# A change to a kernel

A Trainium2 kernel in Tile. Each change is traced through the code before it is run; then its result is given, and at the end why.

## The inputs

From the reference program:

~~~python
D_MODEL = 1024
BATCH = 1
SEQ = 1024
DEPTH = 1
N_RET_HEADS = 4
RET_QK_DIM = 128
RET_V_DIM = 2 * RET_QK_DIM
RET_QK_W = N_RET_HEADS * RET_QK_DIM
RET_V_W = N_RET_HEADS * RET_V_DIM
CHUNK = 128
ROPE_BASE = 10000.0
POOL_WINDOWS = (2, 4, 8, 16)
POOL_GROUPS = len(POOL_WINDOWS)
POOL_GROUP_DIM = 128
POOL_W = POOL_GROUPS * POOL_GROUP_DIM
D_FF = 4 * D_MODEL
IN_COLS = 2 * RET_QK_W + 2 * RET_V_W + POOL_W + 2 * D_MODEL
EPS = 1e-6
kernel_name = "hybrid_retention_pool_gated_block"
_drawn_inputs = setup_inputs
def setup_inputs(seed: int = 0) -> dict:
    key = jax.random.key(seed)
    ks = jax.random.split(key, 16)
    L = DEPTH
    f32 = jnp.float32
    def nrm(k, shape, fan_in):
        return jax.random.normal(k, shape, f32) * (fan_in ** -0.5)
    def gain(k, shape):
        return 1.0 + 0.02 * jax.random.normal(k, shape, f32)
    return {
        "x": jax.random.normal(ks[0], (BATCH, SEQ, D_MODEL), f32),
        "ln_mix": gain(ks[1], (L, D_MODEL)),
        "w_in": nrm(ks[2], (L, D_MODEL, IN_COLS), D_MODEL),
        "b_gate": 0.02 * jax.random.normal(ks[3], (L, 2 * D_MODEL), f32),
        "gn_gain": gain(ks[4], (L, RET_V_W)),
        "w_ret_up": nrm(ks[5], (L, RET_V_W, D_MODEL), RET_V_W),
        "pool_w": nrm(ks[6], (L, POOL_GROUPS, POOL_GROUP_DIM, POOL_GROUP_DIM), POOL_GROUP_DIM),
        "pool_scale": gain(ks[7], (L, POOL_W)),
        "w_pool_up": nrm(ks[8], (L, POOL_W, D_MODEL), POOL_W),
        "w_o": nrm(ks[9], (L, D_MODEL, D_MODEL), D_MODEL),
        "ln_mlp": gain(ks[10], (L, D_MODEL)),
        "w_up": nrm(ks[11], (L, D_MODEL, D_FF), D_MODEL),
        "w_down": nrm(ks[12], (L, D_FF, D_MODEL), D_FF),
        "ln_final": gain(ks[13], (D_MODEL,)),
    }
def setup_inputs(seed=0):
    import zlib
    import numpy as np
    out = dict(_drawn_inputs(seed))
    spreads = {}
    factors = {'ln_mix': 3.295,
     'b_gate': 8.0,
     'gn_gain': 30.74,
     'pool_scale': 23.947,
     'ln_mlp': 12.996,
     'ln_final': 7.477}
    for name, (base, spread) in spreads.items():
        noise = np.random.default_rng([zlib.crc32(name.encode()), seed]).standard_normal(out[name].shape)
        drawn = base * np.exp(spread * noise) if base else spread * noise
        out[name] = __import__('jax').numpy.asarray(drawn.astype(out[name].dtype))
    for name, factor in factors.items():
        out[name] = (out[name] * factor).astype(out[name].dtype)
    return out
~~~

## The kernel

This version passes the check below.

~~~python
from contextlib import ExitStack
import numpy as np
import concourse.bass as bass
import concourse.tile as tile
from concourse import mybir
from concourse._compat import with_exitstack
from concourse.masks import make_identity
F32 = mybir.dt.float32
F32R = mybir.dt.float32r
AF = mybir.ActivationFunctionType
ALU = mybir.AluOpType
PSUM = bass.MemoryType.PSUM
P = 128
D = 1024
S = 1024
KT = D // P
TT = S // P
HALF = 512
NH = 4
DK = 128
DV = 256
CH = 128
WINDOWS = (2, 4, 8, 16)
DFF = 4096
NF = DFF // P
NJ = NF // 2
NLAST = 4
BUILD = ((0,), (1,), (2, 3), ())
BESIDE = {
    1: ("pool", 0), 3: ("pool", 1), 4: ("ret", 0), 5: ("pool", 2),
    6: ("ret", 1), 7: ("pool", 3), 8: ("ret", 2), 9: ("ret", 3),
}
EPS = 1e-6
GAMMA = [1.0 - 2.0 ** (-5.0 - h) for h in range(NH)]
V_LNM, V_GNG, V_BG, V_PSC, V_LNL, V_LNF, V_N = 0, 8, 16, 32, 36, 44, 52
@with_exitstack
def block_kernel(ctx: ExitStack, tc: tile.TileContext, a: dict, out: bass.AP):
    nc = tc.nc
    ctx.enter_context(nc.allow_low_precision("float32 operands are carried as exact pairs"))
    consts = ctx.enter_context(tc.tile_pool(name="consts", bufs=1))
    apool = ctx.enter_context(tc.tile_pool(name="apool", bufs=1))
    wpool = ctx.enter_context(tc.tile_pool(name="wpool", bufs=4))
    rpool = ctx.enter_context(tc.tile_pool(name="rpool", bufs=2))
    stat = ctx.enter_context(tc.tile_pool(name="stat", bufs=2))
    pmm = ctx.enter_context(tc.tile_pool(name="pmm", bufs=5, space=PSUM))
    paux = ctx.enter_context(tc.tile_pool(name="paux", bufs=3, space=PSUM))
    nc.scalar.preload_act_table_set("sigmoid_and_others")
    idle = apool.tile([P, HALF], mybir.dt.bfloat16, tag="a", name="idle", bufs=5)
    nc.vector.memset(idle, 0.0)
    awake = pmm.tile([P, HALF], F32, tag="mm", name="awake")
    for i in range(12):
        nc.tensor.matmul(awake, idle[:, :P], idle, start=True, stop=True)
    ident = consts.tile([P, P], F32, name="ident")
    make_identity(nc, ident)
    ones = consts.tile([P, 2], F32, name="ones")
    nc.gpsimd.memset(ones, 1.0)
    nhalf = consts.tile([P, 4], F32, name="nhalf")
    nc.gpsimd.memset(nhalf, -0.5)
    vec = consts.tile([P, V_N], F32, name="vec")
    decays = consts.tile([P, 3, NH], F32, name="decays")
    mask = consts.tile([P, NH, CH], F32, tag="mask", name="mask")
    corr = consts.tile([P, 4, 16], F32, name="corr")
    BUFS = {"h": 16, "r": 16, "a": 5, "e": 4}
    def a_tile(tag, name, dtype=F32, shape=(P, S)):
        return apool.tile(list(shape), dtype, tag=tag, name=name, bufs=BUFS[tag])
    def pair_tile(tag, name):
        return a_tile(tag, name, F32R, (P, 2, HALF))
    def mm_bank(name):
        return pmm.tile([P, HALF], F32, tag="mm", name=name)
    def aux_bank(name):
        return paux.tile([P, HALF], F32, tag="aux", name=name)
    def w_tile(name, dtype=F32R):
        return wpool.tile([P, 2 * S], dtype, tag="w", name=name)
    def load_raw(src, name):
        raw = rpool.tile([P, S], F32, tag="raw", name=f"raw_{name}")
        nc.sync.dma_start(raw, src)
        return raw
    def split_weights(raw, hi, lo, on_vector=False):
        if on_vector:
            nc.vector.tensor_copy(hi, raw)
        else:
            nc.scalar.activation(hi, raw, AF.Copy)
        nc.vector.tensor_tensor(lo, raw, hi.bitcast(F32), ALU.subtract)
    def load_split(src, hi, lo, name):
        split_weights(load_raw(src, name), hi, lo)
    def load_piece(src, name, cols=P, raw=None, on_vector=False):
        w = w_tile(name)
        raw = raw if raw is not None else load_raw(src, name)
        split_weights(raw, w[:, :S], w[:, S:], on_vector)
        return w.rearrange("p (s k j) -> p s k j", s=2, j=cols)
    def load_wide(src, name, raws=None):
        whi, wlo = w_tile(name + "_hi"), w_tile(name + "_lo")
        for i in range(2):
            sl = slice(i * S, (i + 1) * S)
            raw = raws[i] if raws else load_raw(src[i], f"{name}_{i}")
            split_weights(raw, whi[:, sl], wlo[:, sl])
        return [w.rearrange("p (k j) -> p k j", j=256) for w in (whi, wlo)]
    PASSES = ((0, 0), (0, 1), (1, 0))
    def product(ps, nk, stationary, moving):
        n = nk * len(PASSES)
        i = 0
        for k in range(nk):
            for sa, sb in PASSES:
                nc.tensor.matmul(
                    ps, stationary(k, sa), moving(k, sb), start=i == 0, stop=i == n - 1
                )
                i += 1
    def feature_major(ps, w, x, half, nk=KT, j0=0):
        product(
            ps, nk,
            lambda k, s: w[:, s, k, j0 : j0 + P],
            lambda k, s: x[k][half][:, s, :],
        )
    def split_pair(dst, src):
        nc.scalar.activation(dst[:, 0, :], src, AF.Copy)
        nc.vector.tensor_tensor(dst[:, 1, :], src, dst[:, 0, :].bitcast(F32), ALU.subtract)
    def split_scaled(dst, ps, scale):
        nc.scalar.activation(dst[:, 0, :], ps, AF.Copy, scale=scale)
        nc.vector.scalar_tensor_tensor(
            dst[:, 1, :], ps, scale, dst[:, 0, :].bitcast(F32), ALU.mult, ALU.subtract
        )
    def rstd_of(ssq, name, n):
        tag = f"rstd_{name}" if name[0] == "a" else "rstd"
        rstd = stat.tile([P, n], F32, tag=tag, name=f"rstd_{name}")
        if name[0] == "z":
            nc.scalar.activation(rstd, ssq, AF.Copy, scale=1.0 / D, bias=EPS)
        else:
            nc.vector.tensor_scalar(rstd, ssq, 1.0 / D, EPS, ALU.mult, ALU.add)
        nc.gpsimd.tensor_tensor(rstd, rstd, nhalf[:, :n], ALU.pow)
        return rstd
    def spread(rstd, n, name):
        ps = aux_bank(f"spread_{name}")
        for t in range(n):
            nc.tensor.transpose(
                ps[:, t * P : (t + 1) * P], rstd[:, t : t + 1].to_broadcast([P, P]), ident
            )
        return ps[:, : n * P]
    def token_rstd(sums, name):
        n = sums[0].shape[1] // P
        ps = aux_bank(f"sums_{name}")
        for t in range(n):
            for i, part in enumerate(sums):
                nc.tensor.matmul(
                    ps[:, t : t + 1], part[:, t * P : (t + 1) * P], ones[:, :1],
                    start=i == 0, stop=i == len(sums) - 1,
                )
        return spread(rstd_of(ps[:, :n], name, n), n, name)
    dram = ctx.enter_context(tc.tile_pool(name="dram", bufs=1, space=bass.MemoryType.DRAM))
    def dram_tile(name, shape):
        return dram.tile(list(shape), F32, name=name)
    def pair_dram(name, n):
        return dram_tile(name, (n, P, 2, HALF))
    def store_pair(dst, t):
        nc.gpsimd.dma_start(dst, t.bitcast(F32))
    def load_pair(t, src):
        nc.sync.dma_start(t.bitcast(F32), src)
    B11, B21, B22, T1, T2, T3, T4 = range(7)
    def seven(name, src, moving, done, late=False, after=None, tags="a"):
        raw = w_tile(f"raw_{name}", F32)
        nc.sync.dma_start(raw, src)
        raw = raw.rearrange("p (b j) -> p b j", b=4)
        a11, a12, a22, a21 = (raw[:, i, :] for i in range(4))
        tmp = w_tile(f"tmp_{name}", F32).rearrange("p (b j) -> p b j", b=4)
        p1, u2, u4, s3 = (tmp[:, i, :] for i in range(4))
        s1, s2, s4 = a21, a11, a12
        ws = {}
        def stationary(x, src, *adds):
            for dst, u, v in adds:
                nc.vector.tensor_tensor(dst, u, v, ALU.add)
            ws[x] = pair_tile(tags[len(ws) % len(tags)], f"w{x}_{name}")
            split_pair(ws[x], src)
        def mult(ps, x, ks=range(4), start=True):
            for k in ks:
                for n, (sa, sb) in enumerate(PASSES):
                    nc.tensor.matmul(
                        ps, ws[x][:, sa, k * P : (k + 1) * P], moving[x][k][:, sb, :],
                        start=start and k == 0 and n == 0, stop=k == 3 and n == 2,
                        skip_group_check=not start,
                    )
        X, Y = mm_bank(f"ps_X{name}"), aux_bank(f"ps_Y{name}")
        Z, V = mm_bank(f"ps_Z{name}"), mm_bank(f"ps_V{name}")
        groups = {
            B11: (X, (a11,)),
            T2: (Y, (s2, (s3, a11, a21), (s1, a21, a22), (s2, s1, a11))),
            T1: (Z, (s1,)),
            T3: (V, (s3,)),
        }
        rest = range(4)
        if late:
            rest = (3,)
            for x, (ps, made) in groups.items():
                stationary(x, *made)
                mult(ps, x, range(3))
        def opening(x):
            ps, made = groups[x]
            if not late:
                stationary(x, *made)
            mult(ps, x, rest)
        def closing(ps, x, *made):
            stationary(x, *made)
            mult(ps, x, start=False)
        opening(B11)
        nc.scalar.activation(p1, X, AF.Copy)
        opening(T2)
        nc.vector.tensor_tensor(u2, p1, Y, ALU.subtract)
        closing(X, B21, a12)
        done(0, 0, X)
        if after:
            after()
        opening(T1)
        nc.vector.tensor_tensor(u4, u2, Z, ALU.add)
        opening(T3)
        done(1, 1, V, u4)
        closing(Z, B22, s4, (s4, a12, s2))
        done(0, 1, Z, u2)
        closing(V, T4, a22)
        done(1, 0, V, u2)
    def moving_blocks(lo, hi):
        l0, l1 = lo[:, :HALF], lo[:, HALF:]
        h0, h1 = hi[:, :HALF], hi[:, HALF:]
        yield B11, l0
        nc.vector.tensor_tensor(l0, l0, l1, ALU.subtract)
        yield T1, l0
        nc.vector.tensor_tensor(l1, h1, l1, ALU.subtract)
        yield T3, l1
        yield B22, h1
        nc.vector.tensor_tensor(h1, h1, l0, ALU.add)
        yield T2, h1
        yield B21, h0
        nc.vector.tensor_tensor(h0, h1, h0, ALU.subtract)
        yield T4, h0
    xT = a["xT"].rearrange("(k p) t -> p k t", p=P)
    hT = [[None, None] for _ in range(KT)]
    nc.scalar.dma_start(vec, a["vec"])
    raw_q = rpool.tile([P, S], F32, tag="raw", name="raw_w_qT0")
    xt = [[None] * (KT // 2) for _ in range(2)]
    def load_xT(half, pairs=range(KT // 2)):
        for kp in pairs:
            xt[half][kp] = a_tile("r", f"xT{half}_{kp}", shape=(P, 2, HALF))
            nc.sync.dma_start(
                xt[half][kp], xT[:, 2 * kp : 2 * kp + 2, half * HALF : (half + 1) * HALF]
            )
    xs = []
    def load_x(half):
        for t in range(4 * half, 4 * half + 4):
            xs.append(a_tile("r", f"x_{t}"))
            nc.sync.dma_start(xs[t], a["x"][t * P : (t + 1) * P, :])
    xt[0][0] = a_tile("r", "xT0_0", shape=(P, 2, HALF))
    nc.sync.dma_start(raw_q[:, :HALF], a["w_fm"][0][:, :HALF])
    nc.scalar.dma_start(xt[0][0][:, 0, :], xT[:, 0, :HALF])
    nc.sync.dma_start(xt[0][0][:, 1, :], xT[:, 1, :HALF])
    load_xT(0, (1,))
    nc.sync.dma_start(raw_q[:, HALF:], a["w_fm"][0][:, HALF:])
    raw_k = load_raw(a["w_fm"][4], "w_kT0")
    load_xT(0, (2, 3))
    load_xT(1)
    R1 = a_tile("a", "R1")
    load_x(0)
    cosT, sinT = a_tile("r", "cosT"), a_tile("r", "sinT")
    nc.sync.dma_start(cosT, a["cosT"])
    nc.sync.dma_start(sinT, a["sinT"])
    raw_q1 = load_raw(a["w_fm"][1], "w_qT1")
    load_x(1)
    raw_v = [load_raw(a["w_v"][0][0], "w_v0_0")]
    raw_v.append(load_raw(a["w_v"][0][1], "w_v0_1"))
    for t, name in ((mask, "mask"), (decays, "decays"), (corr, "corr")):
        nc.sync.dma_start(t, a[name])
    def gained_half(half, ks=range(KT)):
        for k in ks:
            hT[k][half] = pair_tile("h", f"hT{k}_{half}")
            split_scaled(
                hT[k][half], xt[half][k // 2][:, k % 2, :], vec[:, V_LNM + k : V_LNM + k + 1]
            )
    w_q = w_tile("w_qT0").rearrange("p (s n) -> p s n", s=2)
    for sl in (slice(0, HALF), slice(HALF, S)):
        split_weights(raw_q[:, sl], w_q[:, 0, sl], w_q[:, 1, sl], on_vector=True)
        if sl.start == 0:
            gained_half(0, range(4))
    w_first = {"qT0": w_q.rearrange("p s (k j) -> p s k j", j=P)}
    w_first["kT0"] = load_piece(None, "w_kT0", raw=raw_k)
    gained_half(0, range(4, KT))
    gained_half(1)
    w_first["qT1"] = load_piece(None, "w_qT1", raw=raw_q1)
    rstd1 = []
    for half in range(2):
        sl = slice(half * HALF, (half + 1) * HALF)
        ssq = stat.tile([P, 4], F32, tag="ssq", name=f"ssq_a{half}")
        for t in range(4):
            xh = xs[half * 4 + t]
            nc.scalar.activation(xh, xh, AF.Square, accum_out=ssq[:, t : t + 1])
        rstd1.append(rstd_of(ssq, f"a{half}", 4))
        nc.vector.tensor_copy(R1[:, sl], spread(rstd1[half], 4, f"a{half}"))
        nc.vector.tensor_tensor(cosT[:, sl], cosT[:, sl], R1[:, sl], ALU.mult)
        nc.vector.tensor_tensor(sinT[:, sl], sinT[:, sl], R1[:, sl], ALU.mult)
    def rotary(*wanted):
        ws, dsts = {}, {}
        for col, name in wanted:
            w = w_first.pop(name, None)
            ws[name] = w if w is not None else load_piece(a["w_fm"][col], f"w_{name}")
            dsts[name] = a_tile("r", name)
        order = [(name, half) for half in range(2) for _, name in wanted]
        for name, half in order:
            dst = dsts[name]
            sl = slice(half * HALF, (half + 1) * HALF)
            ps = mm_bank(f"ps_{name}_{half}")
            feature_major(ps, ws[name], hT, half)
            tmp = a_tile("r", f"rot_{name}_{half}", shape=(P, HALF))
            nc.vector.tensor_tensor(dst[:, sl], ps, cosT[:, sl], ALU.mult)
            nc.vector.tensor_tensor(tmp[64:, :], ps[:64, :], sinT[:64, sl], ALU.mult)
            nc.vector.tensor_tensor(tmp[:64, :], ps[64:, :], sinT[64:, sl], ALU.mult)
            nc.vector.tensor_tensor(dst[:, sl], dst[:, sl], tmp, ALU.add)
        return [dsts[name] for _, name in wanted]
    def values(h):
        w = load_wide(a["w_v"][h], f"w_v{h}", raw_v if h == 0 else None)
        v = []
        for pr in range(TT // 2):
            vt = a_tile("r", f"v{h}_{pr}", F32R, (P, 2, 2, DV))
            ps = mm_bank(f"ps_v{h}_{pr}")
            half = pr // 2
            for i in range(2):
                c0 = (pr % 2 * 2 + i) * P
                product(
                    ps[:, i * DV : (i + 1) * DV], KT,
                    lambda k, s: hT[k][half][:, s, c0 : c0 + P],
                    lambda k, s: w[s][:, k, :],
                )
            for i in range(2):
                t = pr % 2 * 2 + i
                split_scaled(
                    vt[:, :, i, :], ps[:, i * DV : (i + 1) * DV], rstd1[half][:, t : t + 1]
                )
            v.append(vt)
        return v
    def exact(ps, lhs, rhs, start=True, stop=True):
        for n, (sa, sb) in enumerate(PASSES):
            nc.tensor.matmul(
                ps, lhs(sa), rhs(sb), start=start and n == 0, stop=stop and n == len(PASSES) - 1
            )
    retn_dram = dram_tile("retn_dram", (KT, P, S))
    def retain(h, qT, kT, v):
        kz, scm = [], []
        for half in range(2):
            ps = aux_bank(f"ps_kt{h}_{half}")
            for t in range(4):
                c = half * 4 + t
                nc.tensor.transpose(
                    ps[:, t * CH : (t + 1) * CH], kT[:, c * CH : (c + 1) * CH], ident
                )
            kz.append(pair_tile("r", f"kz{h}_{half}"))
            split_scaled(kz[half], ps, decays[:, 0, h : h + 1])
            ps = aux_bank(f"ps_s{h}_{half}")
            for t in range(4):
                c = half * 4 + t
                sl = slice(c * CH, (c + 1) * CH)
                nc.tensor.matmul(
                    ps[:, t * CH : (t + 1) * CH], kT[:, sl], qT[:, sl], start=True, stop=True
                )
            pc = ps.rearrange("p (c i) -> p c i", i=CH)
            nc.vector.tensor_tensor(
                pc, pc, mask[:, h : h + 1, :].to_broadcast([P, 4, CH]), ALU.mult
            )
            scm.append(pair_tile("r", f"scm{h}_{half}"))
            split_pair(scm[half], ps)
        def chunk(pairs, c):
            return lambda s: pairs[c // 4][:, s, c % 4 * CH : (c % 4 + 1) * CH]
        def v_of(c):
            return lambda s: v[c // 2][:, s, c % 2, :]
        qp = [pair_tile("r", f"qp{h}_{i}") for i in range(2)]
        for i in range(2):
            split_pair(qp[i], qT[:, i * HALF : (i + 1) * HALF])
        st = a_tile("r", f"st{h}", shape=(P, 4, DV))
        sp = []
        decay = float(GAMMA[h] ** CH)
        for pr in range(4):
            ps = aux_bank(f"ps_kv{h}_{pr}")
            sp.append(a_tile("r", f"sp{h}_{pr}", F32R, (P, 2, 2, DV)))
            for c in range(pr * 2, min(pr * 2 + 2, TT - 1)):
                i = c % 2
                pc = ps[:, i * DV : (i + 1) * DV]
                exact(pc, chunk(kz, c), v_of(c))
                new = st[:, c % 4, :]
                if c == 0:
                    nc.vector.tensor_copy(new, pc)
                else:
                    nc.vector.scalar_tensor_tensor(
                        new, st[:, (c - 1) % 4, :], decay, pc, ALU.mult, ALU.add
                    )
                split_pair(sp[pr][:, :, i, :], new)
        def st_of(c):
            return lambda s: sp[(c - 1) // 2][:, s, (c - 1) % 2, :]
        rn = []
        for half in range(2):
            rt = a_tile("a", f"rn{h}_{half}", shape=(P, 4, DV))
            bst = stat.tile([P, 4, 6], F32, tag="bst", name=f"bst{h}_{half}", bufs=2)
            mv = stat.tile([P, 4, 2], F32, tag="mv", name=f"mv{h}_{half}", bufs=2)
            rs = stat.tile([P, 4], F32, tag="rs", name=f"rs{h}_{half}", bufs=2)
            for pr in range(2):
                ps = aux_bank(f"ps_ret{h}_{half}_{pr}")
                for i in range(2):
                    c = half * 4 + pr * 2 + i
                    pc = ps[:, i * DV : (i + 1) * DV]
                    exact(pc, chunk(scm, c), v_of(c), stop=c == 0)
                    if c > 0:
                        exact(pc, chunk(qp, c), st_of(c), start=False)
                nc.scalar.activation(
                    rt[:, 2 * pr : 2 * pr + 2, :].rearrange("p c e -> p (c e)"), ps, AF.Copy
                )
            for t in range(4):
                nc.vector.bn_stats(bst[:, t, :], rt[:, t, :])
                nc.vector.bn_aggr(mv[:, t, :], bst[:, t, :])
            nc.vector.tensor_scalar(
                rs, mv[:, :, 1], decays[:, 2, h : h + 1], EPS, ALU.mult, ALU.add
            )
            nc.gpsimd.tensor_tensor(rs, rs, nhalf, ALU.pow)
            nc.vector.tensor_scalar(rs, rs, decays[:, 1, h : h + 1], None, ALU.mult)
            nb = stat.tile([P, 4], F32, tag="nb", name=f"nb{h}_{half}", bufs=2)
            nc.vector.scalar_tensor_tensor(nb, mv[:, :, 0], -1.0, rs, ALU.mult, ALU.mult)
            for t in range(4):
                nc.scalar.activation(
                    rt[:, t, :], rt[:, t, :], AF.Identity,
                    bias=nb[:, t : t + 1], scale=rs[:, t : t + 1],
                )
            rn.append(rt)
        return rn
    def transposed(h, rn):
        for e in range(2):
            dst = a_tile("a", f"retn{h}_{e}")
            for half in range(2):
                ps = aux_bank(f"ps_rt{h}_{e}_{half}")
                for t in range(4):
                    nc.tensor.transpose(
                        ps[:, t * P : (t + 1) * P], rn[half][:, t, e * P : (e + 1) * P], ident
                    )
                nc.scalar.activation(dst[:, half * HALF : (half + 1) * HALF], ps, AF.Copy)
            nc.gpsimd.dma_start(retn_dram[2 * h + e], dst)
    ORDER = (B11, T2, T1, T3, B21, B22, T4)
    hx_dram = pair_dram("hx_dram", 28)
    def mixed_blocks(k):
        blocks = []
        for f in (k, k + 4):
            xf = a_tile("e", f"xf{f}")
            nc.gpsimd.dma_start(xf, a["xT"][f * P : (f + 1) * P, :])
            nc.vector.scalar_tensor_tensor(
                xf, xf, vec[:, V_LNM + f : V_LNM + f + 1], R1, ALU.mult, ALU.mult
            )
            blocks.append(xf)
        for x, src in moving_blocks(*blocks):
            t = pair_tile("e", f"hs{x}_{k}")
            split_pair(t, src)
            store_pair(hx_dram[4 * ORDER.index(x) + k], t)
    q, k, v = [None] * NH, [None] * NH, [None] * NH
    q[0], k[0] = rotary((0, "qT0"), (NH, "kT0"))
    (q[1],) = rotary((1, "qT1"))
    v[0] = values(0)
    for h in range(NH):
        n = h + 1
        if n < NH:
            if n > 1:
                (q[n],) = rotary((n, f"qT{n}"))
            (k[n],) = rotary((NH + n, f"kT{n}"))
        rn = retain(h, q[h], k[h], v[h])
        if n < NH:
            transposed(h, rn)
        if n < NH:
            v[n] = values(n)
        for i in BUILD[h]:
            mixed_blocks(i)
    yp_dram = pair_dram("yp_dram", 8)
    u_dram = dram_tile("u_dram", (4, P, S))
    def pool_input(g):
        w = load_piece(a["w_fm"][8 + g], f"w_pu{g}")
        u = a_tile("e", f"u{g}")
        for half in range(2):
            sl = slice(half * HALF, (half + 1) * HALF)
            ps = mm_bank(f"ps_pu{g}_{half}")
            feature_major(ps, w, hT, half)
            nc.vector.tensor_tensor(u[:, sl], ps, R1[:, sl], ALU.mult)
        nc.gpsimd.dma_start(u_dram[g], u)
    def pool(g):
        win = WINDOWS[g]
        cur = u = load_raw(u_dram[g], f"u{g}")
        two = [a_tile("e", f"win{g}_{i}") for i in range(min(2, win // 2))]
        step = 1
        while step < win:
            nx = two[(step.bit_length() - 1) % 2]
            nc.vector.tensor_copy(nx[:, :step], cur[:, :step])
            nc.vector.tensor_tensor(nx[:, step:], cur[:, step:], cur[:, : S - step], ALU.add)
            cur = nx
            step *= 2
        nc.vector.tensor_tensor(cur[:, :16], cur[:, :16], corr[:, g, :], ALU.mult)
        nc.vector.scalar_tensor_tensor(cur, cur, 1.0 / win, u, ALU.mult, ALU.subtract)
        pw = consts.tile([P, 2, P], F32R, tag="mask", name=f"pw{g}")
        pw_raw = rpool.tile([P, P], F32, tag="raw", name=f"pw_raw{g}")
        nc.sync.dma_start(pw_raw, a["pool_w"][:, g * P : (g + 1) * P])
        split_pair(pw, pw_raw)
        for half in range(2):
            pooled = pair_tile("e", f"pooled{g}_{half}")
            split_pair(pooled, cur[:, half * HALF : (half + 1) * HALF])
            ps = aux_bank(f"ps_pw{g}_{half}")
            exact(ps, lambda s: pw[:, s, :], lambda s: pooled[:, s, :])
            dst = pair_tile("e", f"yps{g}_{half}")
            split_scaled(dst, ps, vec[:, V_PSC + g : V_PSC + g + 1])
            store_pair(yp_dram[2 * g + half], dst)
    hx = [[None] * 4 for _ in range(7)]
    for g in range(4):
        pool_input(g)
    for i, x in enumerate(ORDER):
        for k in range(4):
            hx[x][k] = pair_tile("h" if x in (B11, B21, B22) else "r", f"hx{x}_{k}")
            load_pair(hx[x][k], hx_dram[4 * i + k])
    transposed(NH - 1, rn)
    ret_dram = dram_tile("ret_dram", (KT, P, S))
    sg_dram = dram_tile("sg_dram", (2 * KT, P, S))
    gng = stat.tile([P, 2, KT], F32, tag="gng", name="gng", bufs=1)
    for m in range(2):
        nc.vector.tensor_scalar(
            gng[:, m, :], vec[:, V_GNG : V_GNG + KT], -1.0 if m else 1.0, None, ALU.mult
        )
    def mixer_unit(i, late=False, after=None):
        swish = i < 4
        f0 = i if swish else (i - 4) // 4 * KT + i % 4
        tiles = (f0, f0 + 4)
        o = [a_tile("h", f"mx{i}_{f}") for f in tiles]
        if swish:
            for m, f in enumerate(tiles):
                nc.gpsimd.dma_start(o[m], retn_dram[f])
        left = [2, 2]
        def done(m, half, ps, add=None):
            sl = slice(half * HALF, (half + 1) * HALF)
            dst, f = o[m][:, sl], tiles[m]
            sign = -1.0 if m else 1.0
            y = ps
            if swish:
                t = rpool.tile([P, 2, HALF], F32, tag="raw", name=f"sw{f}_{half}")
                z, sig = t[:, 0, :], t[:, 1, :]
            else:
                z = dst
            if add is not None:
                nc.vector.tensor_tensor(z, add, ps, ALU.add)
                y = z
            if swish:
                nc.scalar.activation(sig, y, AF.Sigmoid, scale=sign)
                nc.vector.scalar_tensor_tensor(
                    dst, dst, gng[:, m, f : f + 1], sig, ALU.mult, ALU.mult
                )
                nc.vector.tensor_tensor(dst, dst, y, ALU.mult)
            else:
                nc.scalar.activation(
                    dst, y, AF.Sigmoid, scale=sign, bias=vec[:, V_BG + f : V_BG + f + 1]
                )
            left[m] -= 1
            if not left[m]:
                nc.gpsimd.dma_start(ret_dram[f] if swish else sg_dram[f], o[m])
        seven(f"mx{i}", a["w_mix"][i], hx, done, late=late, after=after)
    rx_dram = pair_dram("rx_dram", 28)
    rx = [[None] * 4 for _ in range(7)]
    def ret_blocks(k):
        blocks = []
        for f in (k, k + 4):
            r = rpool.tile([P, S], F32, tag="raw", name=f"r{f}")
            nc.sync.dma_start(r, ret_dram[f])
            blocks.append(r)
        for x, src in moving_blocks(*blocks):
            t = pair_tile("e", f"rs{x}_{k}")
            split_pair(t, src)
            store_pair(rx_dram[4 * ORDER.index(x) + k], t)
    def load_rx():
        for i, x in enumerate(ORDER):
            for k in range(4):
                rx[x][k] = pair_tile("h" if x in (B11, T1, B22) else "r", f"rx{x}_{k}")
                load_pair(rx[x][k], rx_dram[4 * i + k])
    for i in range(12):
        mixer_unit(i, late=i == 0, after=load_rx if i == 11 else None)
        if i in BESIDE:
            step, n = BESIDE[i]
            (pool if step == "pool" else ret_blocks)(n)
    m_dram = dram_tile("m_dram", (KT, P, S))
    def ret_unit(i, after=None):
        tiles = (i, i + 4)
        o = [a_tile("h", f"m{f}") for f in tiles]
        for m, f in enumerate(tiles):
            nc.gpsimd.dma_start(o[m], sg_dram[f])
        left = [2, 2]
        def done(m, half, ps, add=None):
            dst, y = o[m][:, half * HALF : (half + 1) * HALF], ps
            if add is not None:
                y = rpool.tile([P, HALF], F32, tag="raw", name=f"yr{tiles[m]}_{half}")
                nc.vector.tensor_tensor(y, add, ps, ALU.add)
            nc.vector.scalar_tensor_tensor(
                dst, y, -1.0 if m else 1.0, dst, ALU.mult, ALU.mult
            )
            left[m] -= 1
            if not left[m]:
                nc.gpsimd.dma_start(m_dram[tiles[m]], o[m])
        seven(f"ret{i}", a["w_ret"][i], rx, done, late=i == 0, after=after)
    ypT = []
    def load_pooled():
        for i in range(8):
            y = pair_tile("r", f"ypT{i}")
            load_pair(y, yp_dram[i])
            ypT.append(y)
    for i in range(4):
        ret_unit(i, after=load_pooled if i == 3 else None)
    ypT = [ypT[i : i + 2] for i in range(0, 8, 2)]
    mixT = []
    for f in range(KT):
        if f % 2 == 0:
            w = load_piece(a["w_pool"][f // 2], f"w_po{f}", cols=256)
        sm = w_tile(f"sm{f}", F32).rearrange("p (i t) -> p i t", i=2)
        nc.sync.dma_start(sm[:, 0, :], sg_dram[KT + f])
        nc.sync.dma_start(sm[:, 1, :], m_dram[f])
        pairs = []
        for half in range(2):
            y, m = (sm[:, i, half * HALF : (half + 1) * HALF] for i in range(2))
            ps = mm_bank(f"ps_yp{f}_{half}")
            feature_major(ps, w, ypT, half, nk=4, j0=(f % 2) * P)
            nc.vector.tensor_tensor(y, y, ps, ALU.mult)
            nc.vector.tensor_tensor(m, m, y, ALU.add)
            dst = pair_tile("h", f"mixT{f}_{half}")
            split_pair(dst, m)
            pairs.append(dst)
        mixT.append(pairs)
    x1_dram = dram_tile("x1_dram", (KT, P, S))
    act_dram = [dram_tile(f"act_dram{i}", (NJ, P, 2, HALF)) for i in range(3)]
    act_dram.append(dram_tile("act_dram3", (NJ, P, HALF)))
    sums2 = a_tile("a", "sums2", shape=(P, 2, HALF))
    def add_squares(sums, src, first, name, spare=None):
        if first:
            nc.scalar.activation(sums, src, AF.Square)
        else:
            sq = (spare or mm_bank)(f"sq_{name}")[:, : src.shape[1]]
            nc.scalar.activation(sq, src, AF.Square)
            nc.vector.tensor_tensor(sums, sums, sq, ALU.add)
    h2 = [[None] * 4 for _ in range(7)]
    for k in range(4):
        x1, gained = {}, {}
        order = [(f, half) for f in (k, k + 4) for half in range(2)]
        if k == 3:
            order = [(f, half) for half in range(2) for f in (k, k + 4)]
        ws = {}
        for f, half in order:
            if f not in ws:
                x1[f] = a_tile("a", f"x1_{f}")
                nc.gpsimd.dma_start(x1[f], a["xT"][f * P : (f + 1) * P, :])
                ws[f] = load_piece(a["w_o"][f], f"w_o{f}")
                gained[f] = a_tile("r", f"gained{f}")
            sl = slice(half * HALF, (half + 1) * HALF)
            ps = mm_bank(f"ps_o{f}_{half}")
            feature_major(ps, ws[f], mixT, half)
            nc.vector.tensor_tensor(x1[f][:, sl], x1[f][:, sl], ps, ALU.add)
            add_squares(sums2[:, half, :], x1[f][:, sl], f == 0, f"{f}_{half}")
            nc.scalar.activation(
                gained[f][:, sl], x1[f][:, sl], AF.Copy,
                scale=vec[:, V_LNL + f : V_LNL + f + 1],
            )
        for f in (k, k + 4):
            nc.gpsimd.dma_start(x1_dram[f], x1[f])
        for x, src in moving_blocks(gained[k], gained[k + 4]):
            h2[x][k] = pair_tile("r" if k < 2 else "h", f"mv{x}_{k}")
            split_pair(h2[x][k], src)
    R2 = a_tile("a", "R2")
    for half in range(2):
        sl = slice(half * HALF, (half + 1) * HALF)
        nc.vector.tensor_copy(R2[:, sl], token_rstd([sums2[:, half, :]], f"b{half}"))
    def up(j):
        o = [a_tile(t, f"act{i}_{j}", shape=(P, 2, HALF)) for i, t in enumerate("rrhh")]
        b11, t2, b21, t1, t3, b22, t4 = (o[i // 2][:, i % 2, :] for i in range(7))
        R = [R2[:, :HALF], R2[:, HALF:]]
        def squared_relu(dst, src, half, op):
            nc.vector.scalar_tensor_tensor(dst, src, 0.0, R[half], op, ALU.mult)
            nc.scalar.activation(dst, dst, AF.Square)
        def done(m, half, ps, add=None):
            dst = ((b11, t3), (b21, b22))[m][half]
            if add is not None:
                nc.vector.tensor_tensor(dst, add, ps, ALU.add)
            squared_relu(dst, ps if add is None else dst, half, ALU.min if m else ALU.max)
            if (m, half) == (0, 1):
                nc.vector.tensor_tensor(t1, b11, t3, ALU.subtract)
                nc.vector.tensor_tensor(t3, b22, t3, ALU.subtract)
                nc.vector.tensor_tensor(t2, b22, t1, ALU.add)
                nc.gpsimd.dma_start(act_dram[0][j], o[0])
                nc.gpsimd.dma_start(act_dram[2][j], o[2])
            if (m, half) == (1, 0):
                nc.vector.tensor_tensor(t4, t2, b21, ALU.subtract)
                nc.gpsimd.dma_start(act_dram[1][j], o[1])
                nc.gpsimd.dma_start(act_dram[3][j], t4)
        seven(
            f"up{j}", a["w_up"][j], h2, done, late=j == 0,
            after=begin_down if j == NJ - 1 else None, tags="ae",
        )
    outT = out.rearrange("(f p) t -> f p t", p=P)
    UNITS = range(4)
    T0, TH = slice(0, HALF), slice(HALF, S)
    x1 = [None] * KT
    def load_x1(i):
        t = w_tile(f"x1b_{i}", F32).rearrange("p (h t) -> p h t", h=2)
        nc.vector.tensor_copy(t[:, :, :1], pu[i][:, 1:, :1].to_broadcast([P, 2, 1]))
        for h in range(2):
            x1[i + 4 * h] = t[:, h, :]
            nc.sync.dma_start(t[:, h, :], x1_dram[i + 4 * h])
    def load_row(j, name):
        t = a_tile("r", name)
        nc.sync.dma_start(t, a["w_down"][j * P : (j + 1) * P, :])
        return t[:, :HALF], t[:, HALF:]
    halves = {}
    def load_half(j, c, name):
        if j % 2 == 0:
            halves[c] = a_tile("r", f"{name}_{j}", shape=(P, 2, HALF))
            for i in range(2):
                nc.sync.dma_start(
                    halves[c][:, i, :],
                    a["w_down"][(j + i) * P : (j + i + 1) * P, c * HALF : (c + 1) * HALF],
                )
        return halves[c][:, j % 2, :]
    def load_act(i, j):
        t = a_tile("r", f"ad{i}_{j}", shape=(P, 2, HALF))
        nc.sync.dma_start(t, act_dram[i][j])
        return t[:, 0, :], t[:, 1, :]
    def row_sums(j, name):
        t = rpool.tile([P, 2, HALF], F32, tag="raw", name=f"{name}{j}")
        return t[:, 0, :], t[:, 1, :]
    def pair(src, name):
        t = pair_tile("h", name)
        split_pair(t, src)
        return t
    def add(dst, x, y):
        nc.vector.tensor_tensor(dst, x, y, ALU.add)
    def operands_a(j):
        (a11, a21), a22 = load_row(j, f"wa_lo{j}"), load_half(j + NJ, 1, "wa_hi")
        b11, t2 = load_act(0, j)
        first = pair(a11, f"da11_{j}"), pair(b11, f"db11_{j}")
        s1, s2 = row_sums(j, "sa")
        add(s1, a21, a22)
        add(s2, s1, a11)
        return first, (pair(s2, f"ds2_{j}"), pair(t2, f"dt2_{j}"))
    def operands_b(j):
        (a12, a22), a21 = load_row(j + NJ, f"wb_hi{j}"), load_half(j, 1, "wb_lo")
        b21, t1 = load_act(1, j)
        first = pair(a12, f"da12_{j}"), pair(b21, f"db21_{j}")
        s1, _ = row_sums(j, "sb")
        add(s1, a21, a22)
        return first, (pair(s1, f"ds1_{j}"), pair(t1, f"dt1_{j}"))
    def operands_c(j):
        (a11, a21), (a12, a22) = load_row(j, f"wc_lo{j}"), load_row(j + NJ, f"wc_hi{j}")
        t3, b22 = load_act(2, j)
        s3, s4 = row_sums(j, "sc")
        add(s3, a11, a21)
        first = pair(s3, f"ds3_{j}"), pair(t3, f"dt3_{j}")
        add(s4, a12, a22)
        add(s4, s4, s3)
        return first, (pair(s4, f"ds4_{j}"), pair(b22, f"db22_{j}"))
    t4s = {}
    def operands_d(j):
        a22 = load_half(j + NJ, 1, "wd_hi")
        if j % 2 == 0:
            t4s[0] = a_tile("r", f"ad3_{j}", shape=(P, 2, HALF))
            for i in range(2):
                nc.sync.dma_start(t4s[0][:, i, :], act_dram[3][j + i])
        return ((pair(a22, f"da22_{j}"), pair(t4s[0][:, j % 2, :], f"dt4_{j}")),)
    plan = [(ops, j) for ops in (operands_a, operands_b, operands_c, operands_d) for j in range(NJ)]
    ready = []
    def prepare(n):
        while len(ready) < min(n, len(plan)):
            ops, j = plan[len(ready)]
            ready.append(ops(j))
    def begin_down():
        prepare(2)
    for j in range(NJ):
        up(j)
    def step(banks, wx, j, start=True, units=UNITS, c0=0, n=HALF):
        w, x = wx
        for i in units:
            for m, (sa, sb) in enumerate(PASSES):
                nc.tensor.matmul(
                    banks[i][:, c0 : c0 + n], w[:, sa, i * P : (i + 1) * P],
                    x[:, sb, c0 : c0 + n],
                    start=start and j == 0 and m == 0, stop=j == NJ - 1 and m == 2,
                    skip_group_check=not start,
                )
    def four(name, tag="mm"):
        first = [mm_bank(f"{name}0")]
        return first + [(mm_bank if tag == "mm" else aux_bank)(f"{name}{i}") for i in range(1, 4)]
    sums_all = a_tile("a", "sums3")
    def spare(name):
        return a_tile("h", name, shape=(P, HALF))
    def run(n, j, first, second=None, start=(True, True)):
        prepare(n + 3)
        for banks, wx, st in zip((first, second), ready[n], start):
            step(banks, wx, j, start=st)
        ready[n] = None
    def sweep(s, *args, then=None, **kw):
        for j in range(NJ):
            run(s * NJ + j, j, *args, **kw)
            if then:
                then(j)
    X, Y = four("ps_dnX"), four("ps_dnY", "aux")
    sweep(0, X, Y)
    pu = [a_tile("a", f"pu{i}", shape=(P, 2, HALF)) for i in UNITS]
    p1, u2 = [t[:, 0, :] for t in pu], [t[:, 1, :] for t in pu]
    u4s = [a_tile("e", f"u4_{i}", shape=(P, 2, HALF)) for i in range(2)]
    u4 = [u4s[i // 2][:, i % 2, :] for i in UNITS]
    for i in UNITS:
        nc.scalar.activation(p1[i], X[i], AF.Copy)
    for i in UNITS:
        nc.vector.tensor_tensor(u2[i], p1[i], Y[i], ALU.subtract)
    Z = four("ps_dnZ", "aux")
    def residual(j):
        if j % 2 == 0 and j < 8:
            load_x1(j // 2)
        if j % 2 == 1 and 2 < j < 11:
            i = j // 2 - 1
            add(x1[i][:, TH], x1[i][:, TH], u2[i])
            y = x1[i + 4][:, T0]
            nc.vector.tensor_tensor(y, y, u2[i], ALU.subtract)
    sweep(1, X, Z, start=(False, True), then=residual)
    for i in UNITS:
        add(x1[i][:, T0], x1[i][:, T0], X[i])
    V = four("ps_dnV")
    for i in UNITS:
        add(u4[i], u2[i], Z[i])
    def second_residual(j):
        if j < 4:
            add_squares(sums_all[:, T0], x1[j][:, T0], j == 0, f"z0_{j}", spare)
            y = x1[j + 4][:, TH]
            nc.vector.tensor_tensor(y, y, u4[j], ALU.subtract)
    sweep(2, V, Z, start=(True, False), then=second_residual)
    for i in UNITS:
        y = x1[i + 4][:, TH]
        nc.vector.tensor_tensor(y, y, V[i], ALU.subtract)
    for i in UNITS:
        add(x1[i][:, TH], x1[i][:, TH], Z[i])
    for f in range(KT):
        add_squares(sums_all[:, TH], x1[f][:, TH], f == 0, f"z1_{f}", spare)
    gained = {}
    def gain(f, tokens):
        half, i = tokens is TH, f // 2
        if f % 2 == 0:
            gained[half, i] = a_tile("r", f"o{int(half)}_{i}", shape=(P, 2, HALF))
        nc.scalar.activation(
            gained[half, i][:, f % 2, :], x1[f][:, tokens], AF.Copy,
            scale=vec[:, V_LNF + f : V_LNF + f + 1],
        )
    def finish(i, t0, n, R3):
        o = gained[t0 >= HALF, i][:, :, t0 % HALF : t0 % HALF + n]
        nc.vector.tensor_tensor(
            o, o, R3.rearrange("p (o t) -> p o t", o=1).to_broadcast([P, 2, n]), ALU.mult
        )
        nc.sync.dma_start(
            outT[2 * i : 2 * i + 2, :, t0 : t0 + n].rearrange("f p t -> p f t"), o
        )
    def normalize(j):
        if j < 4:
            gain(2 * j, TH)
            gain(2 * j + 1, TH)
        if j == 3:
            R3 = token_rstd([sums_all[:, TH]], "z1")
            for i in UNITS:
                finish(i, HALF, HALF, R3)
        if 4 <= j < 8:
            gain(j - 4, T0)
    for j in range(NJ - NLAST):
        run(3 * NJ + j, j, V, start=(False,))
        normalize(j)
    prepare(len(plan))
    def last(i, c0, n):
        for j in range(NJ - NLAST, NJ):
            step(V, ready[3 * NJ + j][0], j, start=False, units=(i,), c0=c0, n=n)
        y = x1[i + 4][:, c0 : c0 + n]
        nc.vector.tensor_tensor(y, y, V[i][:, c0 : c0 + n], ALU.subtract)
    for c0 in (0, 256):
        c = slice(c0, c0 + 256)
        for i in UNITS:
            last(i, c0, 256)
            x = x1[i + 4][:, c]
            sq = spare(f"sq_z0_{i + 4}_{c0}")[:, :256]
            nc.scalar.activation(sq, x, AF.Square)
            if i < 3:
                add(sums_all[:, c], sums_all[:, c], sq)
            f = i + 4
            if f % 2 == 0 and c0 == 0:
                gained[False, f // 2] = a_tile("r", f"o0_{f // 2}", shape=(P, 2, HALF))
            nc.scalar.activation(
                gained[False, f // 2][:, f % 2, c], x, AF.Copy,
                scale=vec[:, V_LNF + f : V_LNF + f + 1],
            )
        ps = token_rstd([sums_all[:, c], sq], f"z0_{c0}")
        for i in UNITS:
            finish(i, c0, 256, ps)
def _tables():
    f32 = np.float32
    half = DK // 2
    inv = (f32(10000.0) ** (-np.arange(half, dtype=f32) * f32(2.0) / f32(DK))).astype(f32)
    ang = (np.arange(S, dtype=f32)[:, None] * inv[None, :]).astype(np.float64)
    cos, sin = np.cos(ang).T, np.sin(ang).T
    cosT = np.concatenate([cos, cos], 0).astype(f32)
    sinT = np.concatenate([sin, -sin], 0).astype(f32)
    mask = np.zeros((P, NH, CH), np.float64)
    decays = np.zeros((P, 3, NH), np.float64)
    i = np.arange(CH, dtype=np.float64)
    for h, g in enumerate(GAMMA):
        mask[:, h] = np.where(i[None, :] >= i[:, None], g ** -(i[:, None] + 1.0), 0.0)
        xi = g ** (i + 1.0) * DK ** -0.5
        decays[:, 0, h] = g ** (CH - 1.0 - i)
        decays[:, 1, h] = xi
        decays[:, 2, h] = xi * xi
    corr = np.ones((P, 4, 16), f32)
    for g, w in enumerate(WINDOWS):
        for t in range(w):
            corr[:, g, t] = w / (t + 1.0)
    return {
        "cosT": cosT, "sinT": sinT, "mask": mask.astype(f32),
        "decays": decays.astype(f32), "corr": corr,
    }
def _pieces(w, cols):
    k, n = w.shape[0] // P, w.shape[1] // cols
    return np.ascontiguousarray(
        w.reshape(k, P, n, cols).transpose(2, 1, 0, 3)
    )
def _wide(w):
    n = w.shape[1] // 256
    return np.ascontiguousarray(
        w.reshape(2, 4, P, n, 256).transpose(3, 0, 2, 1, 4).reshape(n, 2, P, S)
    )
def _units(w, first, second):
    k = w.reshape(2, 4, P, -1, P)
    blocks = [k[0][..., first, :], k[1][..., first, :], k[1][..., second, :], k[0][..., second, :]]
    return np.ascontiguousarray(np.stack(blocks).transpose(3, 2, 0, 1, 4)).reshape(-1, P, 2 * S)
def _columns(v):
    return np.asarray(v).reshape(-1, P).T
def kernel(**inputs):
    import concourse.bacc as bacc
    from concourse.bass_utils import run_bass_kernel_spmd as run
    i = {k: np.asarray(v) for k, v in inputs.items()}
    w_in = i["w_in"][0]
    fm = np.concatenate([w_in[:, :1024], w_in[:, 2048:]], axis=1)
    arrays = {
        "x": i["x"][0],
        "vec": np.concatenate(
            [_columns(i[n][0]) for n in ("ln_mix", "gn_gain", "b_gate", "pool_scale", "ln_mlp")]
            + [_columns(i["ln_final"])],
            axis=1,
        ),
        "xT": i["x"][0].T,
        "w_fm": _pieces(
            np.concatenate([fm[:, :1024], fm[:, 2048:2560]], axis=1), P
        ).reshape(-1, P, S),
        "w_mix": np.concatenate(
            [_units(fm[:, n * P : (n + KT) * P], np.arange(4), np.arange(4, 8)) for n in (8, 20, 28)]
        ),
        "w_v": _wide(w_in[:, 1024:2048]),
        "w_ret": _units(i["w_ret_up"][0], np.arange(4), np.arange(4, 8)),
        "pool_w": i["pool_w"][0].transpose(1, 0, 2).reshape(P, -1),
        "w_pool": _pieces(i["w_pool_up"][0], 256).reshape(-1, P, S),
        "w_o": _pieces(i["w_o"][0], P).reshape(-1, P, S),
        "w_up": _units(i["w_up"][0], np.arange(NJ), np.arange(NJ, NF)),
        "w_down": i["w_down"][0],
    }
    arrays.update(_tables())
    arrays = {f"in_{k}_dram": np.ascontiguousarray(v) for k, v in arrays.items()}
    nc = bacc.Bacc("TRN2", target_bir_lowering=False, num_devices=1)
    aps = {
        k[3:-5]: nc.dram_tensor(k, v.shape, mybir.dt.from_np(v.dtype), kind="ExternalInput").ap()
        for k, v in arrays.items()
    }
    out = nc.dram_tensor("out_0_dram", (D, S), F32, kind="ExternalOutput").ap()
    with tile.TileContext(nc, schedule_with_timeline_sim=True) as tc:
        block_kernel(tc, aps, out)
    r = run(nc, [arrays], core_ids=[0])
    return r.results[0]["out_0_dram"].T.reshape(1, S, D)
~~~

## The check

Each version is built for the chip and then run in the instruction-level simulator with its race detector on. The run must end, and the outputs must be finite and agree with the reference within bounds. A version can fail by a data race, a semaphore race, a deadlock, NaN or inf, wrong values, a read of memory that it has not written, or a refusal by the build. The simulator fills memory that was never written with NaN and refuses most reads of bytes that still belong to an earlier tile. Tile gives a tile its slot at its first write; tiles of one tag take their slots in the order in which the code first writes them, while other ready work may be reordered; a deadlock over slots is found when the kernel is built.

## Change 1, to the kernel above

~~~diff
--- before.py
+++ after.py
@@ -439,6 +439,7 @@
         blocks = []
         for f in (k, k + 4):
             xf = a_tile("e", f"xf{f}")
+            nc.vector.tensor_copy(xf[:, :1], R1[:, S - 1 :])
             nc.gpsimd.dma_start(xf, a["xT"][f * P : (f + 1) * P, :])
             nc.vector.scalar_tensor_tensor(
                 xf, xf, vec[:, V_LNM + f : V_LNM + f + 1], R1, ALU.mult, ALU.mult
@@ -506,7 +507,7 @@
         pool_input(g)
     for i, x in enumerate(ORDER):
         for k in range(4):
-            hx[x][k] = pair_tile("h" if x in (B11, B21, B22) else "r", f"hx{x}_{k}")
+            hx[x][k] = pair_tile("errrhhh"[i], f"hx{x}_{k}")
             load_pair(hx[x][k], hx_dram[4 * i + k])
     transposed(NH - 1, rn)
     ret_dram = dram_tile("ret_dram", (KT, P, S))
@@ -567,7 +568,7 @@
     def load_rx():
         for i, x in enumerate(ORDER):
             for k in range(4):
-                rx[x][k] = pair_tile("h" if x in (B11, T1, B22) else "r", f"rx{x}_{k}")
+                rx[x][k] = pair_tile("errrhhh"[i], f"rx{x}_{k}")
                 load_pair(rx[x][k], rx_dram[4 * i + k])
     for i in range(12):
         mixer_unit(i, late=i == 0, after=load_rx if i == 11 else None)
@@ -594,21 +595,30 @@
                 nc.gpsimd.dma_start(m_dram[tiles[m]], o[m])
         seven(f"ret{i}", a["w_ret"][i], rx, done, late=i == 0, after=after)
     ypT = []
+    w_po, parts = {}, {}
+    def pool_weights(f):
+        w_po[f] = load_piece(a["w_pool"][f // 2], f"w_po{f}", cols=256)
+    def merge_parts(f):
+        parts[f] = w_tile(f"sm{f}", F32).rearrange("p (i t) -> p i t", i=2)
+        nc.sync.dma_start(parts[f][:, 0, :], sg_dram[KT + f])
+        nc.sync.dma_start(parts[f][:, 1, :], m_dram[f])
     def load_pooled():
         for i in range(8):
-            y = pair_tile("r", f"ypT{i}")
+            y = pair_tile("er"[i // 4], f"ypT{i}")
             load_pair(y, yp_dram[i])
             ypT.append(y)
+        pool_weights(0)
+        merge_parts(0)
     for i in range(4):
         ret_unit(i, after=load_pooled if i == 3 else None)
     ypT = [ypT[i : i + 2] for i in range(0, 8, 2)]
     mixT = []
     for f in range(KT):
-        if f % 2 == 0:
-            w = load_piece(a["w_pool"][f // 2], f"w_po{f}", cols=256)
-        sm = w_tile(f"sm{f}", F32).rearrange("p (i t) -> p i t", i=2)
-        nc.sync.dma_start(sm[:, 0, :], sg_dram[KT + f])
-        nc.sync.dma_start(sm[:, 1, :], m_dram[f])
+        if f > 0 and f % 2 == 0:
+            pool_weights(f)
+        if f > 0:
+            merge_parts(f)
+        w, sm = w_po[f - f % 2], parts[f]
         pairs = []
         for half in range(2):
             y, m = (sm[:, i, half * HALF : (half + 1) * HALF] for i in range(2))
~~~

### Trace

1. The diff, hunk by hunk.
 - `mixed_blocks`: a one-column `tensor_copy` from `R1` into each `xf` (tag "e") before its DMA.
 - `hx` loads: the tag becomes `"errrhhh"[i]` over `ORDER = (B11, T2, T1, T3, B21, B22, T4)`. B11 goes from "h" to "e", T4 goes from "r" to "h", and the others stay.
 - `load_rx`: the same string. B11 goes "h" to "e", T1 "h" to "r", B21 and T4 "r" to "h".
 - `load_pooled`: `ypT0..3` go to "e" and `ypT4..7` to "r". `pool_weights(0)` and `merge_parts(0)` move into unit `ret3` (tags "w" and "raw").
 - Mixing loop: the weights and `sm` for f = 0 come from the dictionaries; the others are made in the loop.

2. Is the added copy legal and ordered? `xf[:, :1]` and `R1[:, S - 1 :]` are both [128, 1] fp32 in SBUF on VectorE. `R1` is filled by `nc.vector.tensor_copy(R1[:, sl], ...)` for both halves, so column 1023 has a writer before this read. The DMA then overwrites all 1024 columns of `xf`, a write after a write on one tile, which Tile orders. The copy makes the first write of `xf` wait for `R1`, which the following multiply needs anyway. No value changes.

3. Sizes: `pair_tile` is 2*512*4 = 4096 bytes per partition, equal to the [128, 1024] fp32 tiles already in "e". `BUFS` is unchanged at `{"h": 16, "r": 16, "a": 5, "e": 4}`, so space does not grow.

4. Slot counts for `hx`.
 - "e": B11 with k = 0..3, four tiles, which is all four slots.
 - "r": T2, T1 and T3, twelve of sixteen.
 - "h": B21, B22 and T4, twelve of sixteen, which leaves four for the `mx` tiles, two per unit.

 "h" and "r" fit. "e" is exactly full, so the question is who else writes "e" while these tiles live.

5. Lifetime of `hx[B11]`. Every `mixer_unit(i)` calls `seven(f"mx{i}", a["w_mix"][i], hx, done, ...)`, and `mult` reads `moving[x][k]` for x = B11 and k = 0..3 in each. The loop is `for i in range(12)`. A tile is released only after all its accessors, so the four "e" slots come free only after the B11 matmuls of unit 11.

6. Writers of "e" between unit 0 and unit 11. `BESIDE` puts `pool(0)` after unit 1, `pool(1)` after 3, `ret_blocks(0)` after 4, `pool(2)` after 5, and so on up to `ret_blocks(3)` after 9. `pool` is untouched by the diff: `two = [a_tile("e", f"win{g}_{i}") ...]`, then `pooled` and `yps`, all in "e". `ret_blocks` uses `pair_tile("e", f"rs{x}_{k}")`.
 - Trip i = 0: no side step.
 - Trip i = 1: `pool(0)` has WINDOWS[0] = 2, so there is one `win0_0`, whose first write is `nc.vector.tensor_copy(nx[:, :step], cur[:, :step])`. The "e" slots are hx B11_0, B11_1, B11_2 and B11_3, so none is free.

 Before the change B11 was in "h", and "e" was empty of `hx` here.

7. Can the scheduler set `pool(0)` aside until unit 11 has read B11? Other ready work may be reordered, so vector work of later units could pass the stalled copy. That would be an escape unless some later unit needs a product of `pool(0)`.

 In tag "aux" (3 banks, first written in code order), `pool(0)` writes `ps = aux_bank(f"ps_pw{g}_{half}")` by `exact(ps, ..., pooled)`. Its moving operand `pooled` comes from `cur`, which is `win0_0`. Unit 2 then writes `Y = aux_bank(f"ps_Y{name}")` in `opening(T2)`. The first write of `ps_Ymx2` must follow that of `ps_pw0_0` and `ps_pw0_1`. So unit 2's T2 product waits on `pool(0)`, even with an aux bank free.

8. Does unit 11's B11 really need unit 2's T2? In unit 2, `u2 = p1 - Y` needs `ps_Ymx2`. `u2` lies in `tmp_mx2`, tag "w" with `bufs=4`, and is read by `done(0, 1, Z, u2)` and `done(1, 0, V, u2)`.

 `tmp_mx2` therefore stays held. Unit 3's Y, and every later Y, comes after unit 2's in "aux", so `tmp_mx3` stays held too once its `p1` is written. Unit 4 brings another `tmp`, and so on. Each of units 2..10 keeps a `tmp` that nothing can finish, and "w" has only four slots. The banks Z of these units in "mm" (5 banks) are likewise held until `u2` exists. The work of unit 11 cannot get a weight tile or a bank.

9. The cycle closes:
 - the first write of `win0_0` waits for an "e" slot held by `hx[B11]`;
 - that release waits for unit 11's B11 matmuls;
 - unit 11 waits for "w" and "mm" slots held by unit 2 and later units;
 - unit 2 waits for `ps_Ymx2`;
 - `ps_Ymx2` waits for `ps_pw0_0`, which needs `win0_0`.

 No schedule that keeps the order of first writes per tag escapes it. Had the aux order not decided it, the "raw" tag would also tighten: `u0` and `u1` would hold both slots with their pools unfinished.

10. The remaining places, briefly.
 - `load_rx`: B11 in "e" comes after all `rs` tiles in code order. "r" and "h" take twelve each, and the `hx` tiles there are released by the end of unit 11. No further knot.
 - `load_pooled` in `ret3` runs after `opening(B11)`, so `rx[B11]` has had its last read and `ypT0..3` can take "e". `ypT4..7` use the four "r" slots that T2, T1 and T3 leave.
 - `w_po0` and `sm0` in "w": `raw_ret3` and `tmp_ret3` hold two, and the two of `ret2` come free when it ends.
 - `sm0` reads `sg_dram[8]` and `m_dram[0]`, written by mixer unit 8 and by `ret_unit(0)`; both are issued earlier and Tile tracks them.
 - In the loop, f = 0 uses `parts[0]`, f = 1 uses `w_po[0]`, and f = 7 uses `w_po[6]`; each name is made before its read.

11. Weighing. The copy, the DRAM reads and the moved loads close. The B11 move into "e" fills a four-slot tag for twelve units, while unchanged `pool` and `ret_blocks` code needs that tag from unit 1 onward and `pool(0)` sits upstream of unit 2 through "aux". That is certain on every schedule and is met when slots are assigned, before any value is computed. The forecast is a deadlock over slots, found when the kernel is built.

Verdict before the run: it deadlocks (chance of passing: 3 in 100).

### Result

The version deadlocked.

~~~text
DeadlockException: Deadlock detected!
Tile win0_0_3272 (needed by I-3273, InstTensorCopy from kernel.py::487) is waiting for a slot of tag 'e' of pool 'apool' (bufs=4); all of that tag's slots are held by hx0_0_2892, hx0_1_2894, hx0_2_2896, hx0_3_2898.
Tile tmp_mx4_3633 (needed by I-3654, InstTensorTensor from kernel.py::169) is waiting for a slot of tag 'w' of pool 'wpool' (bufs=4); all of that tag's slots are held by raw_mx3_3452, raw_mx4_3631, tmp_mx2_3310, tmp_mx3_3454.
Tile w6_mx3_3571 (needed by I-3572, InstActivation from kernel.py::115) is waiting for a slot of tag 'a' of pool 'apool' (bufs=5); all of that tag's slots are held by w2_mx2_3406, w2_mx3_3550, w4_mx2_3334, w4_mx3_3478, w6_mx2_3427.
If the tiles on a line above must be live at the same time, raise bufs= for their tag or give some of them another tag.
  line 976, in kernel: with tile.TileContext(nc, schedule_with_timeline_sim=True) as tc:
~~~

## Trying a fix

Step 9 of the trace found this cycle: `win0_0` waits for tag 'e' (bufs=4), filled by `hx0_0` to `hx0_3`; `tmp_mx4` and `w6_mx3` are the jam behind it in 'w' and 'a'. The repair here keeps `hx` out of 'e' while `pool` and `ret_blocks` run.

~~~diff
--- before.py
+++ after.py
@@ -508,5 +508,5 @@
     for i, x in enumerate(ORDER):
         for k in range(4):
-            hx[x][k] = pair_tile("errrhhh"[i], f"hx{x}_{k}")
+            hx[x][k] = pair_tile("rrhrhhr"[i], f"hx{x}_{k}")
             load_pair(hx[x][k], hx_dram[4 * i + k])
     transposed(NH - 1, rn)
~~~

B11 moves to "r", which holds exactly sixteen; "h" holds T1, B21 and B22. With T4 left in "h", twelve `rx` and four `hx` T4 tiles would fill it before unit 11 first writes its second `mx` tile, blocking T4's release. T4 in "r" avoids that second knot: T1 and B22 leave "h" independently of that tile. The remaining risk is the full "r" around `load_rx`, but B11, T2 and T3 free enough. Passing is likely. Chance of passing: 87 in 100.

The patched version passed the check.

The run confirms that the patched slots and their order close (simulator only, not a chip). It does not test the forecast's second knot, with T4 left in "h". The patch cures the fault and adds no ordering operation. It gives up the move of `hx` B11 into "e" and of `hx` T4 into "h", and it puts `hx` T1 in "h". The `rx` and `ypT` tags stay, and the code shows no other place to mend.

## Why change 1 failed

A tag's slot returns only after the last accessor of the tile in it, and tiles of one tag are first written in code order. The check's description gives the second rule; the first is the one that step 5 uses, and the message's list of holders agrees with it. The code supplies the counts. Before the change, B11 was in "h", so no `hx` tile held a slot of "e" while `pool` and `ret_blocks` used that tag between mixer units.

On a chip. The build stops while the instructions are being ordered, so no program exists and nothing reaches a chip.

The trace in hindsight. The forecast was right, and steps 5, 6 and 9 decided it. The message confirms the holders of "e" and two `tmp` tiles held in "w". It names no PSUM tile, but it lists `w4_mx2`, the T2 weights of unit 2, as still held. That fits the aux ordering of step 7, which follows from the rule on first writes.

Step 8 is false in "Each of units 2..10 keeps a `tmp`": the message shows "w" full with `raw_mx3`, `raw_mx4`, `tmp_mx2` and `tmp_mx3`, so `tmp_mx4` gets no slot. It also shows tag "a" full with five weight tiles of units 2 and 3, a block that the trace does not list.

By the slot counts, step 10's "No further knot" is false for the change as written. In unit 11, `load_rx` first writes twelve "h" tiles before the second `mx` tile, and the four `hx` T4 tiles stay until `closing(V, T4, a22)`. That product waits for `done(1, 1, V, u4)`, whose first write is the second `mx` tile. Twelve and four fill the sixteen slots. No run shows this knot, because the first one stops the build and the patched version has T4 in "r".

To carry over. When a change moves long-lived tiles to another pool tag, count that tag's `bufs` and look for a tile of the tag that finds no slot while the moved tiles live, here `win0_0` in "e" between units 1 and 11. It is a deadlock if a last read that must free a slot waits, directly or through the order of another tag, on that tile; a first write that only has to wait is no fault.
